# A change to a kernel

A Trainium2 kernel in raw Bass. Each change is traced through the code before it is run; then its result is given, and at the end why.

## The inputs

From the reference program:

~~~python
D_MODEL = 1024
BATCH = 1
SEQ = 1024
DEPTH = 1
MEM_LEN = 256
EPS = 1e-6
NEG = -1e30
MAX_POS_OFFSET = 4096
MLA_HEADS = 4
MLA_NOPE = 64
MLA_ROPE = 32
MLA_V = 64
MLA_Q_RANK = 192
MLA_KV_RANK = 128
MLA_OUT = MLA_HEADS * MLA_V
ROPE_THETA = 10000.0
LRU_WIDTH = 512
LRU_BLOCKS = 8
LRU_BLOCK = LRU_WIDTH // LRU_BLOCKS
CONV_W = 4
LRU_C = 8.0
DIFF_HEADS = 4
DIFF_DK = 32
DIFF_DV = 2 * DIFF_DK
DIFF_QK = DIFF_HEADS * 2 * DIFF_DK
DIFF_OUT = DIFF_HEADS * DIFF_DV
MIX_WIDTH = MLA_OUT + LRU_WIDTH + DIFF_OUT
IN_SPLITS = (
    MLA_Q_RANK,
    MLA_Q_RANK + MLA_KV_RANK,
    MLA_Q_RANK + MLA_KV_RANK + MLA_ROPE,
    MLA_Q_RANK + MLA_KV_RANK + MLA_ROPE + LRU_WIDTH,
    MLA_Q_RANK + MLA_KV_RANK + MLA_ROPE + 2 * LRU_WIDTH,
    MLA_Q_RANK + MLA_KV_RANK + MLA_ROPE + 2 * LRU_WIDTH + DIFF_QK,
    MLA_Q_RANK + MLA_KV_RANK + MLA_ROPE + 2 * LRU_WIDTH + 2 * DIFF_QK,
)
N_BUCKETS = 32
MAX_DIST = 128
CROSS_HEADS = 4
CROSS_DH = D_MODEL // CROSS_HEADS
~~~

The reference program's inputs, by name, type and shape:

~~~text
x: float32 [1, 1024, 1024]
mem: float32 [1, 256, 1024]
positions: int32 [1, 1024]
rel_bias: float32 [32, 4]
norm_mix: float32 [1, 1024]
w_in: float32 [1, 1024, 2144]
mla_q_norm: float32 [1, 192]
mla_w_uq: float32 [1, 192, 384]
mla_kv_norm: float32 [1, 128]
mla_w_ukv: float32 [1, 128, 512]
lru_conv_w: float32 [1, 4, 512]
lru_conv_b: float32 [1, 512]
lru_w_a: float32 [1, 8, 64, 64]
lru_b_a: float32 [1, 8, 64]
lru_w_x: float32 [1, 8, 64, 64]
lru_b_x: float32 [1, 8, 64]
lru_lambda: float32 [1, 512]
diff_lambda: float32 [1, 4, 32]
diff_norm: float32 [1, 64]
out_norm_mla: float32 [1, 256]
out_norm_lru: float32 [1, 512]
w_out: float32 [1, 1024, 1024]
norm_cross: float32 [1, 1024]
norm_mem: float32 [1, 1024]
w_cq: float32 [1, 1024, 1024]
w_ckv: float32 [1, 1024, 2048]
w_co: float32 [1, 1024, 1024]
norm_ffn: float32 [1, 1024]
peer_w_q: float32 [1, 1024, 1024]
peer_keys: float32 [1, 2, 128, 64]
peer_u: float32 [1, 16384, 1024]
peer_v: float32 [1, 16384, 1024]
norm_final: float32 [1024]
~~~

## The kernel

This version passes the check below. Parts that the changes do not touch are left out, as marked.

~~~python
import math
from contextlib import ExitStack
import concourse.bass as bass
import numpy as np
from concourse import mybir
F32 = mybir.dt.float32
I32 = mybir.dt.int32
U32 = mybir.dt.uint32
ALU = mybir.AluOpType
ACT = mybir.ActivationFunctionType
AX_X = mybir.AxisListType.X
P = 128
D = 1024
KT = D // P
SEQ = 1024
NB = SEQ // P
MEM = 256
# ... lines 18 to 20 left out
MLA_H, NOPE, ROPE, MLA_V = 4, 64, 32, 64
Q_RANK, KV_RANK = 192, 128
MLA_SCALE = 1.0 / math.sqrt(NOPE + ROPE)
ROPE_THETA = 10000.0
LRU_W, LRU_G, CONV_W = 512, 64, 4
LT = LRU_W // P
# ... lines 27 to 32 left out
HEADS, NKEYS, TOPK = 8, 128, 16
EXPERTS = HEADS * TOPK
HALF = 512
W_RING = 4
G_RING = 8
STEP = 8
STEPS = EXPERTS // STEP
# ... lines 40 to 45 left out
_COLS = [("mix", KT), ("cross", KT), ("mem", KT), ("ffn", KT), ("qn", 2), ("kvn", 1), ("yn", KT), ("conv_w", CONV_W * LT),
         ("conv_b", LT), ("gate_b", 2 * LT), ("lam", LT), ("freq", 1), ("sign", 1)]
COL, N_COLS = {}, 0
for _name, _n in _COLS:
    COL[_name] = N_COLS
# ... lines 51 to 65 left out
          ("cross_scores", 0.8), ("cross_mix", 1.5), ("cross_out", 8.9), ("norm_ffn", 1.5), ("peer_q", 8.5),
          ("next_square", 0), ("peer_scores", 1.5), ("top_0", 3.9), ("next_norm", 0), ("next_0", 0), ("next_1", 0),
          ("next_2", 0), ("choose_0", 7.5), ("next_3", 0), ("next_4", 0), ("top_1", 5.0), ("choose_1", 9.0)]
# ... lines 69 to 78 stand in the diff
        out.append((name, FRONT_END * done / total, FRONT_END * (done + n) / total))
        done += n
    return out
TENSOR_STOPS = [
# ... lines 83 to 218 left out
def pieces(p):
    return [i for i, at in enumerate(MEM_AT) if at == p]
LOOPS = [(1, 2, 2), (2, 3, 3), (3, 4, 4), (4, 5, 5), (5, 6, 6), (6, 7, 7), (7, 8, 8)]
GATE_LAG = 1
# ... lines 223 to 231 stand in the diff
OUT_STEPS = 9
SUM_AT, SQUARE_AT, SCALE_AT, STORE_AT, HAND_AT = SUM_LAG, SUM_LAG + 1, SUM_LAG + 1, SUM_LAG + 3, SUM_LAG + 5
END = EXPERTS + SUM_LAG
def program(nc, x, wstream, columns, w_uq, w_ukv, w_gates, keys_t, ffn_gain, final_gain, mem, positions, pos_cols,
            rel_bias, diff_lambda, peer_u, peer_v, out):
    with ExitStack() as ctx:
        def sb(name, shape, dt=F32):
            return ctx.enter_context(nc.sbuf_tensor(name, shape, dt))
        def pb(name, cols):
            return ctx.enter_context(nc.psum_tensor(name, [P, cols], F32))
        def sem(name):
            return ctx.enter_context(nc.semaphore(name))
        rows = sb("rows", [P, 2 * G_RING, D])
        u_rows, v_rows = rows[:, 0:G_RING, :], rows[:, G_RING:2 * G_RING, :]
        w_ring = sb("w_ring", [P, W_RING, 2 * HALF])
        ident = sb("ident", [P, P])
        ones = sb("ones", [P, P])
        cols = sb("cols", [P, N_COLS])
# ... lines 250 to 253 left out
        wgate = sb("wgate", [P, 2, LT, P])
# ... lines 255 to 258 left out
        v_mla = sb("v_mla", [P, NB, MLA_H * MLA_V])
        k_diff = sb("k_diff", [P, 2, SEQ])
        v_diff = sb("v_diff", [P, NB, DIFF_H * DV])
        x_next = sb("x_next", [P, D])
        x_cur = sb("x_cur", [P, D])
# ... lines 264 to 270 left out
        feat_a = sb("feat_a", [P, KT * P])
        feat_b = sb("feat_b", [P, KT * P])
# ... lines 273 to 293 stand in the diff
        latent = feat_a[:, 0:3 * P].rearrange("p (a t) -> p a t", a=3)
        latent_n = feat_a[:, 3 * P:6 * P].rearrange("p (a t) -> p a t", a=3)
# ... lines 296 to 300 left out
        lru_x = e0[:, 0:512].rearrange("p (a t) -> p a t", a=LT)
        lru_a = e0[:, 512:1024].rearrange("p (a t) -> p a t", a=LT)
        lru_t = e1[:, 0:512].rearrange("p (a t) -> p a t", a=LT)
        lru_i = e1[:, 512:1024].rearrange("p (a t) -> p a t", a=LT)
        table = dots[:, 0:BUCKETS * DIFF_H]
        steps_t = acts[:, 0:(BUCKETS - 1) * DIFF_H]
        top_v = feat_b[:, 0:256].rearrange("p (a k) -> p a k", k=TOPK)
        top_i = feat_b[:, 256:512].bitcast(U32).rearrange("p (a k) -> p a k", k=TOPK)
        top_f = feat_b[:, 512:768].rearrange("p (a k) -> p a k", k=TOPK)
        best_v = feat_b[:, 768:896].rearrange("p (a k) -> p a k", k=TOPK)
        best_i = feat_b[:, 896:1024].bitcast(U32).rearrange("p (a k) -> p a k", k=TOPK)
        pick = pT[:, 0:4, :]
        pick_i = pT[:, 4:6, :].bitcast(U32)
        ids_next, g_next = pT[:, 6, :].bitcast(U32), pT[:, 7, :]
# ... lines 315 to 323 left out
        mem_x = (x_cur, xs)
        angle, turns, cosines, sines = (rows[:, 10, i * 256:(i + 1) * 256] for i in range(4))
        ps_sum = pb("ps_sum", D)
# ... lines 327 to 337 left out
        consts_in, g_handed = sem("consts_in"), sem("g_handed")
# ... lines 339 to 341 left out
        consts_made = sem("consts_made")
# ... lines 343 to 347 left out
        pre = {n: sem("pre_" + n) for n in
               ("square", "xs", "turned", "memT", "k_out", "v_out", "abs", "exp", "lamsum",
                "lamexp", "rope_arg", "rope_done", "rope_stored", "band", "stored", "flag", "steps", "limits", "on_diag", "curve_ps",
# ... lines 351 to 371 left out
        x_copied, gain_landed = sem("x_copied"), sem("gain_landed")
        x_handed, ids_handed, v_ids_handed = sem("x_handed"), sem("ids_handed"), sem("v_ids_handed")
# ... lines 374 to 380 stand in the diff
            def __init__(self, semaphore):
                self.sem, self.origin, self.n = semaphore, 0, 0
# ... lines 383 to 392 left out
        def ge(eng, semaphore, value):
            if isinstance(value, int) and value <= 0:
                return
            eng.wait_ge(semaphore, value)
        def bc(ap, shape):
            return ap.broadcast_to(shape)
        def col(name, i=0, n=1):
            return cols[:, COL[name] + i:COL[name] + i + n]
# ... lines 401 to 410 left out
        class Pace:
            def __init__(self, position, opening=None, stops=None):
                self.position, self.opening, self.stops, self.at, self.bp = position, opening, stops, 0, None
                self.first = self.last = self.body = 0
                self.ahead = iter(())
            def start(self, bp):
                self.at, self.bp = 0, bp
            def to(self, r):
                if self.bp is not None:
                    for p in range(self.at, r):
                        self.position(self.bp, p)
                elif self.opening is not None:
                    for p in range(self.at, r):
                        self.opening(p)
                self.at = max(self.at, r)
            def part(self, share):
                self.to(int(self.first + share * (self.last - self.first)) if self.bp is None else next(self.ahead))
            def run(self, front, b):
                for name, self.first, self.last in spans():
                    if name in front:
                        if self.bp is not None:
                            self.ahead = iter(self.stops[self.body][name])
                        self.part(0)
                        front[name](b)
                self.to(FRONT_END)
# ... lines 436 to 439 left out
        def stages(front, last=False):
            return {n: f for n, f in front.items() if n not in FIRST_STAGES and not (last and n in NEXT_STAGES)}
        def row_of(bp, p, lag):
            j = p - lag
# ... lines 444 to 449 stand in the diff
        def key_tiles(b):
            return 2 if isinstance(b, int) and b == 0 else wide[0]
        def turn_groups(b):
            n = key_tiles(b)
            half = (n + 1) // 2 if n <= 4 else 4
            return [(0, half, ps_p[1][:, :]), (half, n, ps_s[:, HALF:] if n <= 4 else ps_p[1][:, :])]
        def wait_more(eng, semaphore, waited, n):
            eng.wait_ge(semaphore, eng.snap(waited) + n)
            eng.reg_add(waited, waited, n)
        block = ctx.enter_context(nc.Block())
        @block.sync
        def _(sp):
            def load_pair(i, n):
                ge(sp, w_used, n - 2 * W_RING + 2)
# ... lines 464 to 469 left out
            def pack(first, last):
                for i in range(first, last):
# ... lines 472 to 474 left out
            sp.dma_start(cols[:, :], columns).then_inc(cols_in, 16)
            sp.dma_start(x_in[:, :], x[0:P, :]).then_inc(x_landed, 16)
            sp.dma_start(table[:, :], rel_bias.partition_broadcast(P)).then_inc(rows_in, 16)
            sp.dma_start(g_cur[:, 0:4 * DK], diff_lambda.partition_broadcast(P)).then_inc(rows_in, 16)
# ... lines 479 to 482 left out
            sp.dma_start(rows[:, 11, :].bitcast(I32), positions.partition_broadcast(P)).then_inc(pos_in, 16)
            sp.dma_start(pos_i[:, :], pos_cols).then_inc(pos_in, 16)
# ... lines 485 to 504 left out
            def store_rows():
                sp.wait_ge(pre["stored"], 16 * (DIFF_H + 1))
                sp.wait_ge(pre["flag"], 1)
# ... lines 508 to 511 left out
                with sp.Else():
                    for reg, value in ((row_at, P), (col_at, 0), (row_step, P), (col_step, 0)):
                        sp.reg_mov(reg, value)
                    with sp.Fori(0, NB) as b:
                        for h in range(DIFF_H + 1):
                            sp.wait_ge(ones_made, 1)
                            sp.wait_ge(pre["band"], b * (DIFF_H + 1) + (h + 1))
                            sp.dma_start(bias_rows[h, bass.ds(b * P + P, P), 0:SEQ], rows[:, h, :]).then_inc(pre["stored"], 16)
                    sp.wait_ge(pre["stored"], 16 * (NB + 1) * (DIFF_H + 1))
# ... lines 521 to 525 left out
            def load_bias(b, h):
                turn = (h + 1) % (DIFF_H + 1)
                at, left = sp.snap(row_at, min_val=0, max_val=SEQ), sp.snap(col_at, min_val=0, max_val=SEQ)
# ... lines 529 to 539 left out
            def load_x(b):
                sp.wait_ge(ones_made, 1)
                ge(sp, bias_used, b * (DIFF_H + 1) - 1)
                sp.dma_start(x_in[:, :], x[bass.ds(b * P, P), :]).then_inc(x_landed, 16)
            def load_rope(b):
# ... lines 545 to 547 left out
                sp.dma_start(rope_t[NOPE:NOPE + ROPE, :, :],
                             rope_d[:, :, bass.ds(b * P, P)].rearrange("c r t -> r c t")).then_inc(rope_landed, 16)
# ... lines 550 to 577 left out
            def opening(p):
# ... lines 579 to 596 left out
            pace = Pace(None, opening)
# ... lines 598 to 600 left out
            pace = Pace(None)
            front["latents"] = lambda b: load_bias(b, 0)
            sp.wait_ge(rest_packed, 16 * (BLOCK_SLICES // 2 - IN_TILES))
            for first, last, wide[0] in LOOPS:
                mask_tiles[0] = max(n for f, _, n in LOOPS if f <= last)
                if first == NB - 1:
                    front["cross_q"] = lambda b: front_loads(b, per_tile * 25, per_tile * 33)
                with sp.Fori(first, last) as b:
                    pace.run(stages(front, last=first == NB - 1), b)
            sp.wait_ge(fin_stored, 16 * NB)
        @block.gpsimd
        def _(pool):
            pool.memset(ident[:, :], 0.0).then_inc(pool_step, 1)
            pool.iota(away_i.bitcast(I32), [[0, 1]], base=P - 1, channel_multiplier=-1).then_inc(consts_made, 1)
            pool.iota(iota_i[:, :], [[1, TOPK]], base=0, channel_multiplier=0).then_inc(consts_made, 1)
            pool.wait_ge(pool_step, 1)
            pool.affine_select(out=ident[:, :], in_=ident[:, :], compare_op=ALU.not_equal, fill=1.0, base=0,
                               pattern=[[-1, P]], channel_multiplier=1).then_inc(consts_made, 1)
            pool.iota(counted.bitcast(I32), [[1, BUCKETS // 2 + 1]], base=0, channel_multiplier=0).then_inc(consts_made, 1)
# ... lines 620 to 624 left out
            pool.wait_ge(pre["flag"], 1)
            for t in (k_mla[:, :, P:], k_diff[:, :, P:], v_mla[:, 1:, :], v_diff[:, 1:, :]):
                pool.memset(t, 0.0).then_inc(cleared, 1)
# ... lines 628 to 634 stand in the diff
            def gather_u(j):
                wait_next(u_used)
# ... lines 637 to 649 stand in the diff
                        wait_next(ids_handed)
                    gather_u(i)
                    if i - GATHER_LAG == FIRST:
                        wait_next(v_ids_handed)
                    gather_v(i - GATHER_LAG)
                for k in range(GATHER_LAG):
                    if more and k == 0:
                        wait_next(ids_handed)
                    if more:
                        gather_u(k)
                    gather_v(EXPERTS - GATHER_LAG + k)
            def bias_of(add, wait, dist, mask, dst, heads):
                for d, h in zip(dst, heads):
                    add(pool.tensor_scalar(d, dist, 0.0, table[:, h:h + 1], ALU.mult, ALU.add))
                wait()
                for j, start in enumerate(bucket_starts()):
                    for m, h in zip(mask, heads):
                        add(pool.tensor_scalar(m, dist, start, steps_t[:, j * DIFF_H + h:j * DIFF_H + h + 1], ALU.is_ge, ALU.mult))
                    wait()
                    for m, d in zip(mask, dst):
                        add(pool.tensor_tensor(d, d, m, ALU.add))
                    wait()
            pool.wait_ge(pre["flag"], 1)
            jumps = pool.alloc_register("jumps_pool")
            pool.reg_load(jumps, flag[0:1, 0:1])
            with pool.If_eq(jumps, 0):
                pool.nop()
            with pool.Else():
# ... lines 678 to 680 left out
                first_ahead, own = lam_t[:, 6:7], lam_t[:, 7:8]
# ... lines 682 to 693 left out
                pool.iota(ahead.bitcast(I32), [[1, SEQ]], base=0, channel_multiplier=-1).then_inc(ahead_made, 1)
                pool.wait_ge(ahead_made, 1)
                pool.tensor_copy(ahead, ahead.bitcast(I32)).then_inc(ahead_made, 1)
# ... lines 697 to 719 left out
            wait_next(ids_handed)
# ... lines 721 to 725 left out
        def _(pe):
# ... lines 727 to 745 left out
            def mem_piece(i):
                if i == 0:
                    pe.wait_ge(pre["memT"], 2 * MT)
                if i < 2 * KT:
                    f, half = i // 2, i % 2
# ... lines 751 to 753 left out
                    at = (f // 2) % 2 * HALF + (f % 2) * MEM
# ... lines 755 to 766 left out
            def opening(p):
# ... lines 768 to 852 left out
            def scores(b, n):
                ge(pe, s_max, 12 * b + n)
                for c0, c1 in key_spans(b):
                    if n < MLA_H:
                        ins = pe.matmul(ps_s[:, c0:c1], q_mla[0:NOPE + ROPE, n, :], k_mla[:, n, c0:c1], start=True, stop=True)
                    else:
                        half = n - MLA_H
# ... lines 860 to 934 left out
            def cross_mix(b):
                pace.part(0.3)
                pe.wait_ge(c_norm, b + 1)
                for g in range(2):
                    for k in range(4):
                        ins = pe.transpose(ps_p[g][:, k * P:(k + 1) * P], e0[:, (4 * g + k) * P:(4 * g + k + 1) * P], ident[:, :])
# ... lines 941 to 968 left out
            for g, (first, n) in enumerate([(0, 3), (3, 4), (7, 4), (11, 4), (15, 2)]):
                front[f"project_{g}"] = lambda b, g=g, first=first, n=n: project(b, g, first, n)
                front[f"next_{g}"] = lambda b, g=g, first=first, n=n: project(b + 1, g, first, n)
            front["next_norm"] = lambda b: turn_scaled(b + 1)
# ... lines 973 to 991 stand in the diff
                project(0, 0, 0, 3)
                curves()
# ... lines 994 to 997 left out
                pe.wait_ge(consts_in, 96)
                mla_up(0)
# ... lines 1000 to 1006 stand in the diff
                with pe.Fori(first, last) as b:
                    pace.start(b - 1)
                    pace.run(stages(front, last=first == NB - 1), b)
            pace.start(NB - 1)
            pace.to(END)
        @block.scalar
        def _(act):
            def copy(dst, src, scale=1.0):
                return act.activation(dst, src, ACT.Copy, scale=scale)
# ... lines 1016 to 1028 left out
            def out_curves():
                act.wait_ge(pre["curve_ps"], 1)
                for h in range(DIFF_H):
                    copy(curve[h][:, 0:near], bc(h_cur[:, h * P:h * P + 1], [P, near]))
                    copy(curve[h][:, near:SEQ], h_cur[:, h * P:(h + 1) * P]).then_inc(pre["curve"], 1)
            def early_exps():
                act.wait_ge(pre["abs"], 1)
# ... lines 1036 to 1041 stand in the diff
                for a in (0, 1, 3):
                    copy(cols[a * ROPE:(a + 1) * ROPE, at], cols[own, at]).then_inc(pre["spread"], 1)
            def rope_sines():
                for c, t in enumerate((cosines, sines)):
# ... lines 1046 to 1048 left out
                    if c == 0:
                        act.nop().then_inc(pre["rope_done"], 1)
                    else:
                        act.activation(t, t, ACT.Copy, scale=col("sign")).then_inc(pre["rope_done"], 1)
            def opening(p):
                for i in pieces(p - 1):
                    i += 1
                    if i <= 2 * KT and i % 4 == 0:
                        f = i // 4 - 1
                        act.wait_ge(w_used, IN_SLICES + 4 * (f + 1))
                        copy(mem_k[:, 2 * f:2 * f + 2, :].rearrange("p a b -> p (a b)"), ps_sum[:, f % 2 * HALF:(f % 2 + 1) * HALF])\
                            .then_inc(pre["k_out"], 1)
                    elif i in (3 * KT, 4 * KT):
                        n = i // KT - 3
                        act.wait_ge(w_used, IN_SLICES + 2 * KT + KT * (n + 1))
                        for t in range(MT):
                            copy(mem_v[:, t, n * 512:(n + 1) * 512], ps_sum[:, t * 512:(t + 1) * 512]).then_inc(pre["v_out"], 1)
            def project_0(b):
                pace.part(1)
                act.wait_ge(w_used, products(b, 6))
                copy(latent.rearrange("p a t -> p (a t)"), ps_p[0][:, 0:3 * P])
                copy(k_swap[NOPE:NOPE + ROPE, :], ps_p[0][96:128, P:2 * P]).then_inc(proj_out[0], 1)
            def project_1(b):
                pace.part(1)
                act.wait_ge(w_used, products(b, 14))
                copy(q_diff.rearrange("p a t -> p (a t)"), ps_p[1][:, 0:2 * P], DIFF_SCALE)
                copy(k_diff[:, :, bass.ds(b * P, P)], ps_p[1][:, 2 * P:4 * P].rearrange("p (a t) -> p a t", a=2)).then_inc(proj_out[1], 1)
            def project_2(b):
                pace.part(1)
                act.wait_ge(w_used, products(b, 22))
                copy(conv_in[:, :, CONV_W - 1:], ps_p[0][:, :].rearrange("p (a t) -> p a t", a=LT)).then_inc(proj_out[2], 1)
            def project_3(b):
# ... lines 1081 to 1083 left out
                act.activation(gelu_g.rearrange("p a t -> p (a t)"), ps_p[1][:, :], ACT.Gelu).then_inc(proj_out[3], 1)
            def project_4(b):
                pace.part(1)
                act.wait_ge(w_used, products(b, 34))
                copy(v_diff[:, bass.ds(b, 1), :].rearrange("p a c -> p (a c)"), ps_p[0][:, 0:2 * P]).then_inc(proj_out[4], 1)
            def mla_up(b):
                act.wait_ge(up_q, b + 1)
                copy(e1[NOPE:NOPE + ROPE, 0:512], ps_p[1][96:128, :]).then_inc(q_swap, 1)
                copy(q_mla[0:NOPE, :, :].rearrange("p a t -> p (a t)"), ps_p[1][0:NOPE, :], MLA_SCALE).then_inc(q_nope, 1)
                act.wait_ge(up_k, b + 1)
                copy(k_mla[0:NOPE, :, bass.ds(b * P, P)], ps_p[0][0:NOPE, :].rearrange("p (a t) -> p a t", a=MLA_H)).then_inc(kv_out, 1)
                act.wait_ge(up_v, b + 1)
                copy(v_mla[:, bass.ds(b, 1), :].rearrange("p a c -> p (a c)"), ps_up).then_inc(kv_out, 1)
            def gates(b):
# ... lines 1098 to 1108 left out
                for i in range(LT):
                    ins = act.activation(lru_t[:, i, :], lru_t[:, i, :], ACT.Tanh, bias=lru_c[:, LT + i:LT + i + 1],
                                         scale=lru_c[:, LT + i:LT + i + 1])
# ... lines 1112 to 1120 left out
            def out_pT(b, m):
                for g, (t0, t1, bank) in enumerate(turn_groups(b)):
                    act.wait_ge(p_turned, 16 * b + (2 * m + g + 1))
                    copy(pT[:, t0:t1, :].rearrange("p a t -> p (a t)"), bank[:, 0:(t1 - t0) * P]).then_inc(pT_made, 1)
# ... lines 1125 to 1135 left out
            def queries(b, n):
                for g in range(2):
                    pace.part((g + 1) / 2)
                    act.wait_ge(w_used, products(b, (50, 82)[n] + 8 * (g + 1)))
                    copy(feat_a[:, g * 512:(g + 1) * 512], ps_p[g][:, :], CROSS_SCALE if n == 0 else 1.0).then_inc(q_out, 1)
            def cross_scores(b):
                act.wait_ge(c_max, b + 1)
                for h in range(CROSS_H):
                    ins = act.activation(e0[:, h * MEM:(h + 1) * MEM], ps_s[:, h * MEM:(h + 1) * MEM], ACT.Exp,
                                         bias=small[:, 64 + h:65 + h], scale=small[:, 5:6], accum_out=small[:, 68 + h:69 + h])
                ins.then_inc(c_exp, 1)
            def cross_mix(b):
                pace.part(0.6)
                for g in range(2):
                    act.wait_ge(c_turned, 2 * b + g + 1)
                    copy(pT[:, 4 * g:4 * g + 4, :].rearrange("p a t -> p (a t)"), ps_p[g][:, :]).then_inc(c_pT, 1)
                pace.part(1)
                for g in range(2):
                    act.wait_ge(co_ps, 2 * b + g + 1)
                    copy(feat_b[:, g * 512:(g + 1) * 512], ps_p[g][:, :]).then_inc(co_out, 1)
            def peer_scores(b):
                act.wait_ge(rooted, b + 1)
                for g in range(2):
                    act.wait_ge(k_ps, 2 * b + g + 1)
                    copy((e0, e1)[g][:, :], ps_s[:, :], small[:, 105:106]).then_inc(k_out, 1)
            def choose(b):
                pace.part(0.5)
                act.wait_ge(g_arg, b + 1)
                act.activation(g_next[:, :], g_next[:, :], ACT.Exp).then_inc(g_exp, 1)
# ... lines 1165 to 1175 left out
                front[f"diff_{h}"] = lambda b, h=h: diff(b, h)
            def position(bp, p):
# ... lines 1178 to 1195 stand in the diff
                   .then_inc(fin_sq, 1)
            def store_out(bp):
                act.wait_ge(ones_made, 1)
                act.wait_ge(fin_made, bp + 1)
                act.dma_start(out[bass.ds(bp * P, P), :], x_cur[:, :]).then_inc(fin_stored, 16)
            def first_norm():
# ... lines 1202 to 1207 stand in the diff
            def second_project():
                project_1(0)
# ... lines 1210 to 1213 left out
            pace = Pace(position, opening, SCALAR_STOPS)
# ... lines 1215 to 1217 left out
            for pace.body, (first, last, wide[0]) in enumerate(LOOPS):
                with act.Fori(first, last) as b:
                    pace.start(b - 1)
                    pace.run(stages(front, last=first == NB - 1), b)
            pace.start(NB - 1)
            pace.to(END)
            square_out(NB - 1)
            store_out(NB - 1)
        @block.vector
        def _(dve):
# ... lines 1228 to 1231 left out
            def rsqrt(y, v, t, step=run):
                step(dve.tensor_scalar(t.bitcast(I32), v.bitcast(I32), 1, None, ALU.logical_shift_right))
                step(dve.tensor_scalar(y.bitcast(I32), t.bitcast(I32), -1.0, float(0x5F3759DF), ALU.mult, ALU.add))
# ... lines 1235 to 1238 left out
            def rsqrt_mean(y, total, h, t, step=run):
                step(dve.tensor_scalar(h, total, 0.5 / D, 0.5 * EPS, ALU.mult, ALU.add))
                step(dve.tensor_scalar(t.bitcast(I32), h.bitcast(I32), 1, None, ALU.logical_shift_right))
                step(dve.tensor_scalar(y.bitcast(I32), t.bitcast(I32), -1.0, float(0x5F3759DF - 0x400000 - 2 ** 31), ALU.mult, ALU.add))
# ... lines 1243 to 1252 left out
            def first_columns():
                dve.memset(ones[:, :], 1.0).then_inc(ones_made, 1)
                dve.wait_ge(cols_in, 16)
                prepare(dve.tensor_scalar(gates_c[:, 0:2 * LT], col("gate_b", 0, 2 * LT), 0.5, None, ALU.mult))
                prepare(dve.tensor_scalar(neg4, col("lam", 0, LT), -1.0, None, ALU.mult))
                dve.tensor_tensor(lam4, col("lam", 0, LT), neg4, ALU.max).then_inc(pre["abs"], 1)
                dve.wait_ge(pre["abs"], 1)
            def buckets():
                dve.wait_ge(consts_made, 4)
# ... lines 1262 to 1271 left out
                for h in range(DIFF_H):
                    dve.tensor_scalar(on_diag[:, h, :], ident[:, :], by_away[:, h:h + 1], None, ALU.mult).then_inc(pre["on_diag"], 1)
# ... lines 1274 to 1287 left out
            def positions_read():
# ... lines 1289 to 1297 left out
                for c, t in enumerate((cosines, sines)):
# ... lines 1299 to 1308 left out
                    dve.nop().then_inc(pre["rope_arg"], 1)
# ... lines 1310 to 1313 left out
                dve.nop().then_inc(pre["flag"], 1)
# ... lines 1315 to 1324 left out
            def decays():
# ... lines 1326 to 1341 left out
                dve.nop().then_inc(pre["decays"], 1)
# ... lines 1343 to 1367 left out
            def norm(b, n):
# ... lines 1369 to 1371 left out
                if n == 2:
                    dve.nop().then_inc(rooted, 1)
# ... lines 1374 to 1448 left out
            def mla(b, h):
# ... lines 1450 to 1455 left out
                if h == MLA_H - 2:
                    dve.nop().then_inc(bias_used, 1)
            def diff(b, h):
# ... lines 1459 to 1466 left out
                dve.nop().then_inc(bias_used, 1)
# ... lines 1468 to 1502 left out
            def add_out(b, first, norm):
                for n in range(2):
# ... lines 1505 to 1508 left out
                    dve.wait_ge(w_used, products(b, first + KT * (n + 1)))
# ... lines 1510 to 1523 left out
            def top16(values, indices, sources, share0, share1):
                n = len(sources)
                for first in (0, 8):
# ... lines 1527 to 1529 left out
                    for v, s in zip(values, sources):
                        dve.max(v[:, first:first + 8], s).then_inc(top_step, 1)
                    part(1)
                    wait_more(dve, top_step, top_waited, n)
                    for v, i, s in zip(values, indices, sources):
                        dve.max_index(i[:, first:first + 8], v[:, first:first + 8], s).then_inc(top_step, 1)
                        if first == 0:
                            dve.match_replace(s, v[:, 0:8], s, -3.0e38).then_inc(top_step, 1)
                    wait_more(dve, top_step, top_waited, 2 * n if first == 0 else n)
            def top(b, g):
                pace.part(0.2)
                wait_more(dve, k_out, keys_waited, 1)
                at = range(8 * g, 8 * g + 8)
                top16([top_v[:, a, :] for a in at], [top_i[:, a, :] for a in at],
                      [(e0, e1)[g][:, k * NKEYS:(k + 1) * NKEYS] for k in range(8)], 0.2, 1.0)
            def choose(b, g):
# ... lines 1546 to 1553 left out
                for i0, i1, n in ((0, NEAR, TOPK), (NEAR, TOPK, NEAR)):
                    at, shape = NEAR * i0 * (TOPK // NEAR), [P, 4, i1 - i0, n]
                    dve.tensor_tensor(sums[:, :, at:at + (i1 - i0) * n].rearrange("p h (i j) -> p h i j", j=n),
# ... lines 1557 to 1561 left out
                g3 = g_next[:, :].rearrange("p (h k) -> p h k", h=HEADS)
                if g:
                    dve.tensor_tensor(g3, best_v[:, :, :], bc(best_v[:, :, 0:1], [P, HEADS, TOPK]), ALU.subtract).then_inc(g_arg, 1)
                c4 = slice(4 * TOPK * g, 4 * TOPK * (g + 1))
# ... lines 1566 to 1570 left out
                run(dve.scalar_tensor_tensor(pick[:, 0, c4], pick[:, 1, c4], float(NEAR - TOPK), pick[:, 0, c4], ALU.add, ALU.max))
                run(dve.tensor_scalar(pick[:, 1, c4], pick[:, 0, c4], float(NEAR), float(NEAR * (TOPK - NEAR)), ALU.mult, ALU.add))
                run(dve.scalar_tensor_tensor(pick[:, 1, c4], pick[:, 0, c4], float(TOPK), pick[:, 1, c4], ALU.mult, ALU.min))
# ... lines 1574 to 1584 left out
                run(dve.scalar_tensor_tensor(ids_next[:, c4], pick[:, 2, c4], float(NKEYS), pick[:, 3, c4], ALU.mult, ALU.add))
# ... lines 1586 to 1588 left out
                dve.wait_ge(g_exp, b + 1)
                run(dve.tensor_reduce(small[:, 106:106 + HEADS], g3, AX_X, ALU.add))
                run(dve.reciprocal(small[:, 114:114 + HEADS], small[:, 106:106 + HEADS]))
# ... lines 1592 to 1598 stand in the diff
                    dve.wait_ge(consts_in, 96)
                dve.wait_ge(u_used, b * EXPERTS + G_RING)
                dve.tensor_copy(ids_u[:, FIRST:], ids_next[:, FIRST:]).then_inc(ids_handed, 1)
                dve.scalar_tensor_tensor(h_cur[:, :], x_next[:, :], small[:, 105:106], ffn_row[:, :], ALU.mult, ALU.mult)\
                   .then_inc(handed, 1)
# ... lines 1604 to 1612 stand in the diff
                dve.wait_ge(x_handed, b + 1)
            front = {
# ... lines 1615 to 1624 left out
            def multiply_row(bp, p):
                dve.wait_ge(u_landed[p % G_RING], bp * (16 * EXPERTS // G_RING) + 16 * (p // G_RING + 1))
                row = u_rows[:, p % G_RING, :]
                dve.tensor_tensor_reduce(row, h_cur[:, :], row, 1.0, 0.0, ALU.mult, ALU.add, dots[:, p:p + 1]).then_inc(u_used, 1)
            def position(bp, p):
                if p < EXPERTS:
# ... lines 1631 to 1635 left out
                    scale_out(bp - 1)
                if ends_block(bp, p, HAND_AT):
# ... lines 1638 to 1650 stand in the diff
                    dve.wait_ge(acts_made, at * STEPS + s + 1)
                    if s == 0:
                        dve.wait_ge(g_handed, at + 1)
                    a = slice(s * STEP, (s + 1) * STEP)
                    dve.tensor_tensor(coef[:, a], g_cur[:, a], acts[:, a], ALU.mult).then_inc(coef_made, 1)
# ... lines 1656 to 1663 stand in the diff
                out_steps.start(bp * OUT_STEPS)
                rsqrt_mean(out_stat[:, 2:3], out_stat[:, 0:1], out_stat[:, 1:2], out_stat[:, 3:4], out_run)
                assert out_steps.n == OUT_STEPS
                dve.wait_ge(gain_landed, 16)
# ... lines 1668 to 1674 stand in the diff
                positions_read()
                gain_mem()
# ... lines 1677 to 1681 left out
            pace = Pace(position, None, VECTOR_STOPS)
# ... lines 1683 to 1688 left out
            for pace.body, (first, last, wide[0]) in enumerate(LOOPS):
                with dve.Fori(first, last) as b:
                    steps.start(origin if first < 2 else b * block_steps + (origin - 2 * block_steps))
                    pace.start(b - 1)
                    pace.run(stages(front, last=first == NB - 1), b)
                    hand_ids(b)
                    if first < 2:
                        origin, block_steps = origin + steps.n, steps.n
                    assert steps.n == block_steps - norm_steps * (first == NB - 1), (steps.n, block_steps)
            pace.start(NB - 1)
            pace.to(END)
            sum_out(NB - 1)
            scale_out(NB - 1)
def kernel(x, mem, positions, rel_bias, norm_mix, w_in, mla_q_norm, mla_w_uq, mla_kv_norm, mla_w_ukv, lru_conv_w, lru_conv_b,
# ... lines 1703 to 1715 left out
    at = np.cumsum([0, Q_RANK, KV_RANK, ROPE, LRU_W, LRU_W, 256, 256, 256])
# ... lines 1717 to 1752 left out
    ins = {
        "x": A(x)[0], "wstream": wstream, "columns": columns, "w_uq": w_uq, "w_ukv": w_ukv, "w_gates": w_gates, "keys_t": keys_t,
        "ffn_gain": A(norm_ffn)[0], "final_gain": A(norm_final), "mem": A(mem)[0], "positions": A(positions)[0],
        "pos_cols": A(positions)[0].reshape(NB, P).T,
        "rel_bias": A(rel_bias).reshape(-1), "diff_lambda": A(diff_lambda)[0].reshape(-1), "peer_u": A(peer_u)[0],
        "peer_v": A(peer_v)[0],
    }
    ins = {k: np.ascontiguousarray(v) for k, v in ins.items()}
# ... lines 1761 to 1766 left out
~~~

## The check

Each version is built for the chip and then run in the instruction-level simulator with its race detector on. The run must end, and the outputs must be finite and agree with the reference within bounds. A version can fail by a data race, a semaphore race, a deadlock, NaN or inf, wrong values, a read of memory that it has not written, or a refusal by the build. The simulator fills memory that was never written with NaN and refuses most reads of bytes that still belong to an earlier tile.

## Change 1, to the kernel above

~~~diff
--- before.py
+++ after.py
@@ -69,10 +69,6 @@
 FIRST_STAGES = ["norm_mix"] + [f"project_{g}" for g in range(5)]
 NEXT_STAGES = ["next_square", "next_norm"] + [f"next_{g}" for g in range(5)]
 FRONT_END = EXPERTS
-def on_vector(j):
-    return j % SHARE == SHARE - 1
-def sum_index(j):
-    return j - j // SHARE
 def spans():
     total, done, out = sum(n for _, n in PIECES), 0, []
     for name, n in PIECES:
@@ -223,9 +219,8 @@
 DIAG_LAG = STEP + 2
 SUM_LAG = STEP + 5
 GATHER_LAG = STEP + 4
-SHARE = 8
-SUM_ROWS = EXPERTS - EXPERTS // SHARE
-SUM_SLOTS = G_RING - G_RING // SHARE
+GROUP = P // 2
+DIAGS = 8
 FIRST = EXPERTS // 2
 NEAR = 4
 PAIRS = NEAR * TOPK + (TOPK - NEAR) * NEAR
@@ -273,21 +268,22 @@
         conv_in = sb("conv_in", [P, LT, P + CONV_W - 1])
         h_last = sb("h_last", [P, LT])
         small = sb("small", [P, 128])
-        gates_c = sb("gates_c", [P, 2 * LT])
+        gates_c = cols[:, COL["gate_b"]:COL["gate_b"] + 2 * LT]
         lru_c = sb("lru_c", [P, 2 * LT])
         lam_t = sb("lam_t", [P, 8])
-        pos_i = sb("pos_i", [P, NB], I32)
         pos_q = sb("pos_q", [P, NB])
-        flag = sb("flag", [P, 1], I32)
-        iota_i = sb("iota_i", [P, TOPK], I32)
         iota_f = sb("iota_f", [P, TOPK])
         ids_u = sb("ids_u", [P, EXPERTS], U32)
         ids_v = sb("ids_v", [P, EXPERTS], U32)
         g_cur = sb("g_cur", [P, EXPERTS])
         dots = sb("dots", [P, EXPERTS])
         acts = sb("acts", [P, EXPERTS])
+        iota_i = acts[:, 0:TOPK].bitcast(I32)
+        pos_i = acts[:, TOPK:TOPK + NB].bitcast(I32)
+        flag = acts[:, EXPERTS - 1:EXPERTS].bitcast(I32)
         coef = acts
-        diag = sb("diag", [P, 4, P])
+        diag = sb("diag", [P, DIAGS, GROUP])
+        ident_pair = sb("ident_pair", [P, GROUP])
         out_stat = sb("out_stat", [P, 8])
         rope_t = wuq[:, 1, 0:2 * P].rearrange("p (c t) -> p c t", c=2)
         k_swap = wuq[:, 1, 2 * P:3 * P]
@@ -374,7 +370,7 @@
         u_landed = [sem(f"u_landed{i}") for i in range(G_RING)]
         v_landed = [sem(f"v_landed{i}") for i in range(G_RING)]
         u_used, v_used = sem("u_used"), sem("v_used")
-        v_added = sem("v_added")
+        pair_made = sem("pair_made")
         acts_made, coef_made, diag_made = sem("acts_made"), sem("coef_made"), sem("diag_made")
         fin_sum, fin_sq, fin_made, fin_stored = sem("fin_sum"), sem("fin_sq"), sem("fin_made"), sem("fin_stored")
         class Steps:
@@ -444,6 +440,12 @@
             if j >= 0:
                 return (bp, j) if j < EXPERTS else (bp, None)
             return (bp, None) if isinstance(bp, int) and bp == 0 else (bp - 1, j + EXPERTS)
+        low, high = slice(0, GROUP), slice(GROUP, P)
+        def by_group(first, last):
+            for at, own in ((low, low), (low, high), (high, low), (high, high)):
+                column = slice(first + (own is high), last, 2)
+                row = slice(first + (at is high), last, 2)
+                yield at, column, own, row
         def ends_block(bp, p, at):
             return p == at and not (isinstance(bp, int) and bp == 0)
         wide = [NB]
@@ -628,7 +630,7 @@
             pool.memset(curve[DIFF_H][:, 0:SEQ], 0.0).then_inc(pre["blank"], 1)
             for h in range(DIFF_H, -1, -1):
                 pool.memset(curve[h][:, SEQ:CURVE], NEG).then_inc(pre["blank"], 1)
-            waited = dict.fromkeys((u_used, v_used, v_added, ids_handed, v_ids_handed), 0)
+            waited = dict.fromkeys((u_used, v_used, ids_handed, v_ids_handed), 0)
             def wait_next(semaphore):
                 waited[semaphore] += 1
                 pool.wait_ge(semaphore, waited[semaphore])
@@ -637,13 +639,9 @@
                 pool.indirect_dma_start(u_rows[:, j % G_RING, :], None, peer_u,
                                         bass.IndirectOffsetOnAxis(ap=ids_u[:, j:j + 1], axis=0)).then_inc(u_landed[j % G_RING], 16)
             def gather_v(j):
-                if on_vector(j):
-                    wait_next(v_added)
-                else:
-                    wait_next(v_used)
-                ids = ids_u if j < FIRST else ids_v
+                wait_next(v_used)
                 pool.indirect_dma_start(v_rows[:, j % G_RING, :], None, peer_v,
-                                        bass.IndirectOffsetOnAxis(ap=ids[:, j:j + 1], axis=0)).then_inc(v_landed[j % G_RING], 16)
+                                        bass.IndirectOffsetOnAxis(ap=ids_v[:, j:j + 1], axis=0)).then_inc(v_landed[j % G_RING], 16)
             def retrieve(more):
                 for i in range(GATHER_LAG, EXPERTS):
                     if i == FIRST:
@@ -973,19 +971,23 @@
             for h in range(4):
                 front[f"mla_{h}"] = lambda b, h=h: mla(b, h)
                 front[f"diff_{h}"] = lambda b, h=h: diff(b, h)
-            def add_row(bp, p):
-                bp, j = row_of(bp, p, SUM_LAG)
-                if j is not None and not on_vector(j):
-                    n = sum_index(j)
-                    pe.wait_ge(diag_made, bp * SUM_ROWS + n + 1)
+            def add_rows(bp, p):
+                bp, last = row_of(bp, p, SUM_LAG)
+                if last is None or last % 2 == 0:
+                    return
+                pair = (last - 1, last)
+                pe.wait_ge(diag_made, bp * EXPERTS + last + 1)
+                for j in pair:
                     pe.wait_ge(v_landed[j % G_RING], bp * (16 * EXPERTS // G_RING) + 16 * (j // G_RING + 1))
-                    if j == 0:
-                        ge(pe, fin_sum, bp)
-                    for c in range(2):
-                        ins = pe.matmul(ps_sum[:, c * 512:(c + 1) * 512], diag[:, n % 4, :], v_rows[:, j % G_RING, c * 512:(c + 1) * 512],
-                                        start=(n == 0), stop=(n == SUM_ROWS - 1), skip_group_check=True)
-                    ins.then_inc(v_used, 1)
-            pe.nop().then_inc(v_used, SUM_SLOTS)
+                if last == 1:
+                    ge(pe, fin_sum, bp)
+                for c in range(2):
+                    for j, own in zip(pair, (low, high)):
+                        ins = pe.matmul(ps_sum[own, c * 512:(c + 1) * 512], diag[:, j % DIAGS, :], v_rows[:, j % G_RING, c * 512:(c + 1) * 512],
+                                        start=(last == 1), stop=(last == EXPERTS - 1), skip_group_check=True)
+                        if c:
+                            ins.then_inc(v_used, 1)
+            pe.nop().then_inc(v_used, G_RING)
             pe.wait_ge(ones_made, 1)
             pe.wait_ge(consts_made, 3)
             def first_project():
@@ -1000,7 +1002,7 @@
             def first_mla():
                 pe.wait_ge(cleared, 6)
                 mla(0, 0)
-            pace = Pace(add_row, opening, TENSOR_STOPS)
+            pace = Pace(add_rows, opening, TENSOR_STOPS)
             pace.run(front | {"project_0": lambda b: first_project(), "project_1": lambda b: second_project(),
                               "mla_up": lambda b: first_up(), "mla_0": lambda b: first_mla()}, 0)
             for pace.body, (first, last, wide[0]) in enumerate(LOOPS):
@@ -1036,6 +1038,11 @@
                 act.activation(small[:, 12:12 + LT], small[:, 8:8 + LT], ACT.Exp, scale=-1.0).then_inc(pre["exp"], 1)
                 act.wait_ge(pre["lamsum"], 1)
                 act.activation(lam_t[:, 2:4], lam_t[:, 0:2], ACT.Exp).then_inc(pre["lamexp"], 1)
+            def pair_ident():
+                act.wait_ge(consts_made, 3)
+                for half in (low, high):
+                    copy(ident_pair[half, :], ident[half, half]).then_inc(pair_made, 1)
+                act.wait_ge(pair_made, 2)
             def spread_angles():
                 act.wait_ge(cols_in, 16)
                 at, own = slice(COL["freq"], COL["freq"] + 2), slice(NOPE, NOPE + ROPE)
@@ -1178,18 +1185,19 @@
                 if p % STEP == STEP - 1 and p < EXPERTS:
                     s = p // STEP
                     act.wait_ge(u_used, bp * EXPERTS + (G_RING + (s + 1) * STEP))
-                    act.activation(acts[:, s * STEP:(s + 1) * STEP], dots[:, s * STEP:(s + 1) * STEP], ACT.Gelu).then_inc(acts_made, 1)
+                    for at, column, own, row in by_group(s * STEP, (s + 1) * STEP):
+                        ins = act.activation(acts[at, column], dots[own, row], ACT.Gelu)
+                    ins.then_inc(acts_made, 1)
                 if ends_block(bp, p, SQUARE_AT):
                     square_out(bp - 1)
                 if ends_block(bp, p, STORE_AT):
                     store_out(bp - 1)
                 bp, j = row_of(bp, p, DIAG_LAG)
-                if j is not None and not on_vector(j):
-                    n = sum_index(j)
+                if j is not None:
                     if j % STEP == 0:
                         act.wait_ge(coef_made, bp * STEPS + (j // STEP + 1))
-                    act.wait_ge(v_used, bp * SUM_ROWS + (n + SUM_SLOTS - 3))
-                    act.activation(diag[:, n % 4, :], ident[:, :], ACT.Copy, scale=coef[:, j:j + 1]).then_inc(diag_made, 1)
+                    act.wait_ge(v_used, bp * EXPERTS + (j + G_RING - DIAGS + 1))
+                    act.activation(diag[:, j % DIAGS, :], ident_pair[:, :], ACT.Copy, scale=coef[:, j:j + 1]).then_inc(diag_made, 1)
             def square_out(bp):
                 act.wait_ge(fin_sum, bp + 1)
                 act.activation(hT[:, :, :].rearrange("p a t -> p (a t)"), x_cur[:, :], ACT.Square, accum_out=out_stat[:, 0:1])\
@@ -1202,6 +1210,7 @@
                 square_x(0, 0)
                 spread_angles()
                 square_mem()
+                pair_ident()
             def first_project():
                 project_0(0)
                 out_curves()
@@ -1592,7 +1601,9 @@
                 run(dve.tensor_tensor(g3, g3, bc(small[:, 114:114 + HEADS].unsqueeze(2), [P, HEADS, TOPK]), ALU.mult))
             def hand_first_ids(b):
                 if not (isinstance(b, int) and b == 0):
-                    dve.wait_ge(v_used, (b - 1) * SUM_ROWS + (sum_index(FIRST) + SUM_SLOTS))
+                    dve.wait_ge(v_used, (b - 1) * EXPERTS + (FIRST + G_RING))
+                for at, column, own, row in by_group(0, FIRST):
+                    dve.tensor_copy(ids_v[at, column], ids_next[own, row])
                 dve.tensor_copy(ids_u[:, 0:FIRST], ids_next[:, 0:FIRST]).then_inc(ids_handed, 1)
             def hand_ids(b):
                 if isinstance(b, int) and b == 0:
@@ -1604,9 +1615,13 @@
                 dve.wait_ge(handed, b + 1)
             def hand_gates(b):
                 ge(dve, coef_made, b * STEPS)
-                dve.tensor_copy(g_cur[:, :], g_next[:, :]).then_inc(g_handed, 1)
+                for at, column, own, row in by_group(0, EXPERTS):
+                    ins = dve.tensor_copy(g_cur[at, column], g_next[own, row])
+                ins.then_inc(g_handed, 1)
             def hand_last_ids(b):
-                dve.tensor_copy(ids_v[:, FIRST:], ids_u[:, FIRST:]).then_inc(v_ids_handed, 1)
+                for at, column, own, row in by_group(FIRST, EXPERTS):
+                    ins = dve.tensor_copy(ids_v[at, column], ids_u[own, row])
+                ins.then_inc(v_ids_handed, 1)
             def hand_x(b):
                 ge(dve, fin_stored, 16 * b)
                 dve.tensor_copy(x_cur[:, :], x_next[:, :]).then_inc(x_handed, 1)
@@ -1638,13 +1653,6 @@
                     hand_x(bp)
                 if p == HAND_AT and not (isinstance(bp, int) and bp == NB - 1):
                     copy_x(bp + 1)
-                at, j = row_of(bp, p, SUM_LAG)
-                if j is not None and on_vector(j):
-                    dve.wait_ge(v_landed[j % G_RING], at * (16 * EXPERTS // G_RING) + 16 * (j // G_RING + 1))
-                    dve.wait_ge(v_added, at * (EXPERTS // SHARE) + (j + G_RING) // SHARE)
-                    dve.wait_ge(coef_made, at * STEPS + (j // STEP + 1))
-                    dve.scalar_tensor_tensor(x_cur[:, :], v_rows[:, j % G_RING, :], coef[:, j:j + 1], x_cur[:, :], ALU.mult, ALU.add)\
-                       .then_inc(v_added, 1)
                 at, last = row_of(bp, p, GATE_LAG + 1)
                 if last is not None and last % STEP == STEP - 1:
                     s = last // STEP
@@ -1656,8 +1664,7 @@
                     if s == STEPS - 1 and p < EXPERTS:
                         hand_gates(bp)
             def sum_out(bp):
-                dve.wait_ge(v_used, bp * SUM_ROWS + (SUM_ROWS + SUM_SLOTS))
-                dve.wait_ge(v_added, bp * (EXPERTS // SHARE) + (EXPERTS + G_RING) // SHARE)
+                dve.wait_ge(v_used, bp * EXPERTS + (EXPERTS + G_RING))
                 dve.tensor_tensor(x_cur[:, :], x_cur[:, :], ps_sum[:, :], ALU.add).then_inc(fin_sum, 1)
             def scale_out(bp):
                 dve.wait_ge(fin_sq, bp + 1)
@@ -1668,7 +1675,6 @@
                 dve.scalar_tensor_tensor(x_cur[:, :], x_cur[:, :], out_stat[:, 2:3], gain_row[:, :], ALU.mult, ALU.mult)\
                    .then_inc(fin_made, 1)
             dve.nop().then_inc(u_used, G_RING)
-            dve.nop().then_inc(v_added, G_RING // SHARE)
             def first_latents():
                 buckets()
                 scale_mem()
~~~

### Trace

1. The hunks in order.
- `on_vector` and `sum_index` go.
- Constants: `SHARE`, `SUM_ROWS`, `SUM_SLOTS` become `GROUP = 64`, `DIAGS = 8`.
- SBUF: `gates_c` becomes a view of `cols`; `iota_i`, `pos_i`, `flag` become views of `acts` at columns 0:16, 16:24, 127:128; `diag` becomes [P, 8, 64]; `ident_pair` [P, 64] is new.
- Semaphores: `v_added` out, `pair_made` in.
- `by_group` is new.
- Pool: `gather_v` waits only `v_used` and reads only `ids_v`.
- PE: `add_rows` sums two rows into the halves of `ps_sum`; the nop gives 8.
- ACT: `pair_ident`, a four-part Gelu, a diag for every row.
- DVE: `hand_first_ids`, `hand_gates`, `hand_last_ids` permute; the add into `x_cur` and the `v_added` waits go; `sum_out` waits 128 + 8.

2. Does the permutation sum the right experts? For `by_group(0, 8)`: (low, low) gives columns 0,2,4,6 from rows 0,2,4,6; (low, high) gives columns 1,3,5,7 on partitions 0-63 from rows 0,2,4,6 of tokens 64-127; (high, low) gives even columns from rows 1,3,5,7 of tokens 0-63; (high, high) gives odd columns from odd rows. So column 0 holds tokens 0-63 twice, expert 0 below and expert 1 above. Column 1 does the same for tokens 64-127. `diag[:, j % DIAGS, :]` is two stacked 64x64 identities times `coef[:, j:j+1]`, so output m is coef[m]·v[m] + coef[64+m]·v[64+m]. `zip(pair, (low, high))` sends even columns to partitions 0-63 and odd to 64-127. `ids_v`, `g_cur` and `acts` all use the same map, and every first index is even. The values agree.

3. PSUM flags. At `last == 1` four matmuls start: low and high in bank c=0, then in c=1. The Trainium skill's PSUM page says a first matmul clears the whole bank but only on the quadrants it writes; low covers quadrants 0-1, high 2-3. Neither clears the other. The outputs are 64 wide at partitions 0 and 64, which are column-tile starts, and different column tiles may share a bank. Each half gets 64 matmuls per bank, with stop at 127.

4. `v_used` counts. The nop gives 8. Gather 0 waits 1, gather 8 waits 9, which is row 0 summed; gather 136 waits 137, row 128 overall. Row j's increment sits on its c=1 matmul, and matmuls complete in program order, so c=0 has finished too. PE waits `v_landed` for both members; 16 gathers per slot per block give 256, matching `16 * EXPERTS // G_RING`.

5. The diag ring. ACT row j waits `bp * 128 + j + 1`. With 8 initial counts, that means rows up to j-8 are summed, exactly the prior holder of slot j % 8. PE waits `diag_made` at last + 1. Row 8 waits 9, row 127 waits 128; block 1 row 0 waits 129, meaning row 120 of block 0. All hold.

6. Can pairing deadlock? PE position p takes last = p - 13; p=14 takes (0,1), p=0 of the next block takes (114,115), p=12 takes (126,127), and the tail to 141 reaches p=140, last=127. ACT at position j+10 needs row j-8, summed by PE no later than position j+6; the old four-slot ring needed about row j-4 at j+9, so this is looser. Gather j+8 is issued after gather_u(j+20), so multiply j+21 needs PE at j+14 at worst, a margin of seven positions. A pair never needs a gather beyond its own odd row, and the ring of 8 holds it. No cycle shows.

7. The removed DVE waits. `x_cur` is now touched only by `hand_x` and the finishing steps. `sum_out(bp-1)` at position 13 waits for all 128 rows, and `last == 1` at PE position 14 waits `fin_sum` bp. Did `v_added` also protect `ids_v[:, FIRST:]` in `hand_last_ids`? Its call is left out. However, no row is a vector row now; the `v_used` wait in `sum_out`, now 128 + 8, proves every row's gather finished.

8. `ids_v[:, 0:FIRST]` is new traffic. The overwrite waits `(b-1)*128 + 72`: rows 0-63 of the previous block summed, hence their gathers landed. The four copies precede the `ids_u` copy that increments `ids_handed` on the same queue, and VectorE is strict FIFO. Pool passes `ids_handed` before gather_v(0) of that block. The first block takes the same path without the wait. Rows from 64 wait `v_ids_handed`, raised on the last of four copies.

9. Gelu and gates. `acts[at, column]` takes four elements at step 2 from `dots[own, row]`, with starts 0 and 64; the last of four increments `acts_made`. DVE multiplies the whole step after `acts_made`. The next block's Gelu into those columns follows the diag reads, which ACT's `v_used` waits for later rows cover, since PE waits `diag_made` before it raises `v_used`. `hand_gates` waits `coef_made` b·16 before overwriting `g_cur`, and step 0 waits `g_handed`.

10. `ident_pair`: `consts_made` 3 follows the affine select of `ident`, from Pool with no ACT dependence. `pair_made` 2 closes before any diag. Source `ident[high, high]` is the lower-right identity. Good.

11. `gates_c` in place: `first_columns` waits `cols_in` 16, then writes 0.5·gate_b over itself with identical patterns. ACT's `spread_angles` writes other columns, freq and sign. No later `gate_b` reader is printed.

12. `acts` aliases. `steps_t` is `acts[:, 0:124]`, so `iota_i` and `pos_i` share bytes with it, while `flag` at 127 does not. Question: can the `pos_cols` DMA or its read meet `steps_t`? `first_latents` runs `buckets()` before `positions_read()`. The printed user of `steps_t` is Pool's `bias_of`, after `pre["flag"]`, by which point positions have been read. The writer of `steps_t` is left out; were it in `buckets`, it would collide with the position load. This stays open. Placing `flag` beyond 124 fits a layout made with `steps_t` in view.

13. `flag` against Gelu: column 127 is first written by Gelu at step 15, after Pool's gathers, which follow its `reg_load`. Fine for Pool; other engines' loads are left out.

14. Space: `diag` keeps 2 KiB, `ident_pair` adds 256 B, and removed tensors give back at least 132 B. Growth is about 0.1 KiB; the total cannot be formed.

15. Weighing: no printed line produces a failure. The riskiest new access is `pos_i` inside `steps_t`, closed only as far as `pool.wait_ge(pre["flag"], 1)` before the printed reads; a race there is the main alternative. The riskiest new PSUM access, the two-half accumulation, is closed by clearing per quadrant. The forecast is a pass, with moderate confidence.

Verdict before the run: it passes the check (chance of passing: 66 in 100).

### Result

The version passed the check. It also gave the right result on a Trainium2 chip.

## Why change 1 passed

A near version failed with a data race:

~~~text
RaceCondition: Single-core race (core 0)
WRITE(acts) without proper synchronization with prior op READ(acts) which is Pool_sequencer instruction #45, but this WRITE is only synchronized with Pool_sequencer instructions through #32.
Prior Instruction I-1763 :  PL TensorLoad wait:S[pre_flag]>=1 out=[R[Pool_jumps_pool]] in=[dt.int32@acts_set+24:[[128, 1], [1, 1]]] 
Current Instruction I-23482 : DVE TensorTensor out=[dt.float32@acts_set:[[128, 128], [1, 124]]] in=[dt.float32@dots_set+4:[[128, 128], [1, 124]], dt.float32@dots_set:[[128, 128], [1, 124]]] op=AluOpType.subtract  update:S[pre_steps]++1
~~~

From that version to this one:

~~~diff
--- before.py
+++ after.py
@@ -281,5 +281,5 @@
         iota_i = acts[:, 0:TOPK].bitcast(I32)
         pos_i = acts[:, TOPK:TOPK + NB].bitcast(I32)
-        flag = acts[:, TOPK + NB:TOPK + NB + 1].bitcast(I32)
+        flag = acts[:, EXPERTS - 1:EXPERTS].bitcast(I32)
         coef = acts
         diag = sb("diag", [P, DIAGS, GROUP])
~~~

The most fragile place is `acts`, which now carries `iota_i`, `pos_i` and `flag` beside `steps_t = acts[:, 0:(BUCKETS - 1) * DIFF_H]`, which is 31 × 4 = 124 columns. The line that keeps it right is `flag = acts[:, EXPERTS - 1:EXPERTS].bitcast(I32)`: column 127, past columns 0 to 123.

The near version had `flag` at `TOPK + NB`, column 24. Its message names the pair exactly. Pool's TensorLoad I-1763 reads `acts_set+24` after `pre_flag`. The VectorE subtract I-23482 writes 124 columns from column 0 and increments `pre_steps`; its waits cover Pool only through #32, while the read is #45. `pre["flag"]` orders the flag's writing before that load, but nothing orders the load before the overwrite. The rule comes from the message: a later write needs an ordering after every earlier read of those bytes. Moving the word removes the overlap, so no wait is needed.

Column 127 is overwritten by Gelu only at step 15, which needs `u_used` from rows that Pool gathers after its `reg_load`. The flag reads of other engines, and the reads of `pos_i` and `iota_i`, are left out; the simulator run reported no race on them. The near version on a chip: not run.

The trace in hindsight. The forecast was right. Step 12 decided it by noting that `flag` at 127 lies outside `acts[:, 0:124]`, and step 13 closed Pool's load against Gelu. Step 7 overstates one point: it says `x_cur` is touched only by `hand_x` and the finishing steps, but the printed `mem_x = (x_cur, xs)` uses it too; the verdict did not rest on this.

Step 12 left `pos_i` open because the writer of `steps_t` was unseen, and step 15 named it the main risk. The message shows that writer: a VectorE subtract over 124 columns that increments `pre_steps`. The read that raced was Pool's load of `flag`, not one of `pos_i`. The passing simulator run settles the `pos_i` doubt there, and the chip gave the right result. "Placing `flag` beyond 124 fits a layout" was a guess that the near run bears out. Step 7 rested on an unprinted call of `hand_last_ids`, and step 13 left other engines' loads open.

To carry over. When a small tensor becomes a view of a shared buffer, compute its columns against every other view of that buffer, and for each overlap find the wait that orders each engine's last read, register loads included, before the next write.
